# A change to a kernel

A Trainium2 kernel in Tile. Each change is traced through the code before it is run; then its result is given, and at the end why.

## The inputs

From the reference program:

~~~python
D_MODEL = 1024
BATCH = 1
SEQ = 512
DEPTH = 2
DEC_BATCH = 1
DEC_SEQ = 64
PAST_LEN = 512
CHUNK = 64
Q_BLOCK = 128
N_AB_LAYERS = (DEPTH + 1) // 2
N_SB_LAYERS = DEPTH // 2
N_SUB = 3
DN_HEADS = 8
DN_DK = 64
DN_DV = 64
DN_WIDTH = DN_HEADS * DN_DK
DN_CONV = 4
SC_WIDTH = D_MODEL // 2
SC_CONV = 3
AB_PROJ = 3 * DN_WIDTH + DN_HEADS * DN_DV + 2 * DN_HEADS + 3 * SC_WIDTH
AB_OUT = DN_HEADS * DN_DV + SC_WIDTH
SB_HEADS = 16
SB_DH = D_MODEL // SB_HEADS
SB_WIDTH = SB_HEADS * SB_DH
D_FF = 2816
NORM_EPS = 1e-6
kernel_name = 'hybrid_gdn_shortconv_stickbreak_stream_step'
~~~

The reference program's inputs, by name, type and shape:

~~~text
x_prompt: float32 [1, 512, 1024]
x_sample: float32 [1, 64, 1024]
c_prompt: float32 [1, 1024]
c_sample: float32 [1, 1024]
state_delta: float32 [1, 1, 8, 64, 64]
state_qkv_conv: float32 [1, 1, 3, 1536]
state_sconv: float32 [1, 1, 2, 512]
cache_k: float32 [1, 1, 16, 512, 64]
cache_v: float32 [1, 1, 16, 512, 64]
norm_g: float32 [2, 3, 1024]
ada_w: float32 [2, 1024, 9216]
ada_b: float32 [2, 9216]
ff_w_in: float32 [2, 2, 1024, 5632]
ff_w_out: float32 [2, 2, 2816, 1024]
ab_w_in: float32 [1, 1024, 3600]
ab_conv_qkv: float32 [1, 4, 1536]
dn_A_log: float32 [1, 8]
dn_dt_bias: float32 [1, 8]
dn_norm_g: float32 [1, 64]
sc_conv: float32 [1, 3, 512]
ab_w_out: float32 [1, 1024, 1024]
sb_w_qkv: float32 [1, 1024, 3072]
sb_w_out: float32 [1, 1024, 1024]
final_g: float32 [1024]
~~~

## The kernel

This version passes the check below. Parts that the changes do not touch are left out, as marked.

~~~python
from contextlib import ExitStack
import concourse.bass as bass
import concourse.tile as tile
from concourse import mybir
from concourse._compat import with_exitstack
import concourse._compat as _compat
def _warn_once_fixed(msg, *args, **kwargs):
    kwargs.pop("level", None)
    pass
_compat.warn_once_per_call_stack = _warn_once_fixed
_compat.log.warn_once_per_call_stack = _warn_once_fixed
try:
# ... lines 13 to 21 left out
OP = mybir.AluOpType
AX = mybir.AxisListType
P = 128
NT = 576
NPR = 512
HALF = ((0, 288), (288, 576))
# ... lines 28 to 33 left out
RAW = 582
# ... lines 35 to 38 left out
LOV = ((),())
# ... lines 40 to 89 left out
    return sum(len(t[2]) for t in gr)
# ... lines 91 to 168 left out
        ps = any(str(x.space) == bass.MemoryType.PSUM for x in ins + [out])
# ... lines 170 to 190 left out
    def __init__(self, model, pool, bufs=1):
        self.m, self.pool, self.bufs = model, pool, bufs
    def tile(self, shape, dt, name, bufs=None):
        kw = {"bufs": bufs} if bufs else {}
        t = self.pool.tile(shape, dt, name=name, **kw)
        self.m.alloc((id(self), name), bufs or self.bufs, t.tensor.name)
        return t
    def free(self, name, bufs=None):
# ... lines 199 to 203 left out
        _, kt, r = at
        half = r.start // 288
        return self.t[:, half, kt % 2, kt // 2, r.start - 288 * half:r.stop - 288 * half]
class Sched:
# ... lines 208 to 214 left out
    def spawn(self, gen, at=0.0, low=False):
# ... lines 216 to 235 left out
    def finish(self, t):
        self.until(lambda: t[2])
    def until(self, done):
        while not done():
            u = min(self.tasks, key=lambda v: v[0])
            self.m.t["PE"] = max(self.clock, u[0], self.room())
            self._step(u)
@with_exitstack
def encoder_step(ctx: ExitStack, tc: tile.TileContext, a, o):
    nc = tc.nc
    M = Model()
    pairs = plan()
    grans, offs, off = [], {}, 0
    for i, pr in enumerate(pairs):
# ... lines 250 to 254 left out
    wst = Ring(M, ctx.enter_context(tc.tile_pool(name="wst", bufs=3)), 3)
    wsp = Ring(M, ctx.enter_context(tc.tile_pool(name="wsp", bufs=4)), 4)
    psum = Ring(M, ctx.enter_context(tc.tile_pool(name="psum", bufs=4, space=bass.MemoryType.PSUM)), 4)
    S = Sched(M, lambda: psum.free("a"))
    dram = Ring(M, ctx.enter_context(tc.tile_pool(name="dram", bufs=2, space=bass.MemoryType.DRAM)), 2)
    ctx.enter_context(tc.manual_schedule())
    V, A, G, T = (Eng(M, n, e) for n, e in (("DVE", nc.vector), ("ACT", nc.scalar), ("POOL", nc.gpsimd),
# ... lines 262 to 264 left out
        outs, ins = ([x] if hasattr(x.tensor, "bufs") else [] for x in (out, in_))
# ... lines 266 to 270 left out
    x = base.tile([P, 8, NT], F32, name="x")
# ... lines 272 to 281 left out
    ident, Ule, Lgt, Ulb, Lgb, vis = (cm[:, i, :] for i in range(6))
    sm = {}
    c0 = 0
    for n, sh in SMALL:
# ... lines 286 to 288 left out
        v = small[:, c0:c0 + k]
        if len(sh) == 2:
            v = v.rearrange("p (a b) -> p a b", b=sh[1])
        if len(sh) == 3:
            v = v.rearrange("p (a b c) -> p a b c", b=sh[1], c=sh[2])
        sm[n] = v
# ... lines 295 to 300 stand in the diff
        if nxt[0] < len(grans):
            i, g = grans[nxt[0]]
            nxt[0] += 1
            n = blocks(pairs[i][g]) * P
            t = wst.tile([P, 1024], F32, name="stage")
            st[i, g] = t
            dma(t[:, :n], bass.AP(tensor=a["w"].tensor, offset=a["w"].offset + offs[i, g],
                                                ap=[[n, P], [1, n]]))
    def seven(i):
        return i < len(pairs) and pairs[i][0][0][2] == EVEN_ODD
    S2M = [False]
    ss = {}
    spool = [None]
    HB = 4 * P
    def w_split(i, src, E=V, by_dma=False):
        n = Model.size(src)
        if n == HB:
            h, l = (wsp.tile([P, HB], F32R, name=m, bufs=1) for m in ("wh3", "wl3"))
# ... lines 319 to 331 stand in the diff
        if n in (1, 3):
            ss[i, n] = spool[0].tile([P, 1152], F32, name="ss", bufs=2)[:, :1024]
        x1, x2 = ss[i, 1], ss.get((i, 3))
        if n == 1:
            V.tensor_sub(x1[:, HB:], a21, a22)
        if n == 2:
            V.tensor_sub(x1[:, :HB], x1[:, HB:], a11)
        if n == 3:
            V.tensor_sub(x2[:, :HB], a11, a21)
        if n == 4:
# ... lines 342 to 376 stand in the diff
            w_dma()
    pos = [0]
    def dense(evacs, ks=None, inter=False, mid=None):
        evacs = evacs if isinstance(evacs, (list, tuple)) else [evacs]
        i0, n = pos[0], len(evacs)
        pos[0] += n
        wts = [None] * n
        for half, (t0, t1) in enumerate(HALF):
            if half == 1 and mid:
                mid()
            for q in range(n):
                i = i0 + q
                tiles = [t for gr in pairs[i] for t in gr]
                if half == 0:
                    wts[q] = wt.pop(i)
                if n == 1:
                    w_prep(i + 1, half)
                elif half == q and not inter:
# ... lines 395 to 399 left out
                def mm(g, k):
                    b = g * len(pairs[i]) // len(tiles)
                    wh, wl = wts[q][b]
                    c = (nk * (g - b * len(pairs[i][0])) + k) * P
                    kt = (ks or tiles[g][2])[k]
                    f, l = k == 0, k == nk - 1
                    H, L = (XH, XL) if ks is None else SRC
# ... lines 407 to 410 left out
                    T.matmul(ps[g], wh[:, c:c + P], H[:, kt, t0:t1], start=f, stop=False)
                    T.matmul(ps[g], wh[:, c:c + P], L[:, kt, t0:t1], start=False, stop=False)
                    T.matmul(ps[g], wl[:, c:c + P], H[:, kt, t0:t1], start=False, stop=l)
# ... lines 414 to 425 left out
    TH, TL = {}, {}
    def dense7(evac):
        i = pos[0]
        pos[0] += 1
        nxt7 = seven(i + 1)
        h0, h1 = slice(0, 288), slice(288, 576)
# ... lines 432 to 435 left out
        order = (("P1", 0, x11), ("P2", 0, x21), ("P6", 1, t(2)), ("P5", 1, t(1)), ("P7", 2, t(3)), ("P3", 2, x22),
                 ("P4", 3, t(4)))
        bank = {}
        for n, (name, u, xf) in enumerate(order):
            b = {"P2": "b", "P5": "c", "P3": "c"}.get(name, "a")
# ... lines 441 to 443 left out
            c0 = HB if name in ("P2", "P5", "P3") else 0
            for k in range(4):
                c = c0 + k * P
                H, L = xf(k)
                f, e = k == 0 and name in ("P1", "P2", "P5"), k == 3
                kw = {"skip_group_check": True}
                T.matmul(bank[b], wh[:, c:c + P], H, start=f, stop=False, **kw)
                T.matmul(bank[b], wh[:, c:c + P], L, start=False, stop=False, **kw)
                T.matmul(bank[b], wl[:, c:c + P], H, start=False, stop=e, **kw)
                S.tick()
            evac(name, bank[b])
# ... lines 455 to 472 stand in the diff
        nc.gpsimd.dma_start(out, in_, accum_op=OP.add)
        M.issue("POOL", [out], [in_], 1000.0)
        M.t["ACC"] = max(M.t["ACC"], M.t["POOL"] + 1300.0) + 4.0 * P * Model.size(out) / 130.0
        M.mark([out], [in_], M.t["ACC"] + 700.0, "POOL")
    def t_task(pool, ready):
# ... lines 478 to 481 left out
        def parts(n, t):
            A.activation(TH[0][:, n], t, AF.Copy)
            V.tensor_sub(TL[0][:, n], t, TH[0][:, n].bitcast(F32))
        t1, t4 = (TL[0][:, n].bitcast(F32) for n in (0, 3))
        for n, t, par in ((0, t1, 0), (3, t4, 1)):
            A.activation(TL[0][:, n], H(par, 0), AF.Copy)
            acc_dma(t, L(par, 0))
        while not ready():
            yield S.clock + 500.0
        t3, t2 = (pool.tile([P, 1152], F32, name="ss", bufs=2).rearrange("p (k t) -> p k t", t=288) for _ in range(2))
        V.tensor_add(t3, H(0, 1), L(0, 1))
        V.tensor_add(t2, H(1, 1), L(1, 1))
        yield M.ready(t1, t2, t3)
        acc_dma(t1, t3)
        acc_dma(t3, t2)
        acc_dma(t2, t1)
        acc_dma(t4, t2)
# ... lines 499 to 502 left out
        parts(0, t1)
        yield M.ready(t4) + 2000.0
        parts(3, t4)
    def dense_first(evacs, feed):
        pos[0] = 2
        ps = {}
        def mm(q, kt):
            for half, (t0, t1) in enumerate(HALF):
                for g in range(2):
# ... lines 512 to 515 left out
                    T.matmul(ps[q, g, half], wh[:, c:c + P], XH[:, kt, t0:t1], start=kt == 0, stop=False)
                    T.matmul(ps[q, g, half], wh[:, c:c + P], XL[:, kt, t0:t1], start=False, stop=False)
                    T.matmul(ps[q, g, half], wl[:, c:c + P], XH[:, kt, t0:t1], start=False, stop=kt == 7)
        for step in FIRST.split():
            if step[0] == "f":
                feed(int(step[1]))
            elif step == "s":
                feed.scales[0](1)
            elif step == "t":
                feed.scales[1]()
                feed.scales[2](1)
            else:
                q, kt = int(step[0]), int(step[1])
                mm(q, kt)
                if kt == 7:
                    wt.pop(q)
# ... lines 532 to 538 left out
    def rsqrt(v, y, t):
        V.tensor_scalar(y.bitcast(I32), v.bitcast(I32), -0.5, float(0x5F1FFFF9), op0=OP.mult, op1=OP.add)
        d = 3.17e-7
        for c1, c2 in ((0.703952253 * 2.38924456, -0.703952253), (1.5 * (1 + d), -0.5 * (1 + d))):
# ... lines 543 to 546 left out
    def stats(pool, m, half, E=G):
        t0, t1 = HALF[half]
# ... lines 549 to 560 left out
        ps = psum.tile([P, 6], F32, name="a")[:96, :n]
# ... lines 562 to 574 left out
    def norm(pool, half, out):
# ... lines 576 to 580 left out
        late = []
        for kt in range(8):
# ... lines 583 to 588 left out
    def modulated(pool, l, s, dsh=DSH):
        def out(kt, half, r):
            t0 = HALF[half][0]
# ... lines 592 to 603 left out
            E = V if kt in LOV[half] else G
# ... lines 605 to 608 left out
        for t0, t1 in HALF:
# ... lines 610 to 612 left out
    def residual(l, s, m, half, ps):
        S.until(lambda: (l, s * 3 + 2) in made)
        t0 = HALF[half][0]
        for c0, c1, g in GROUPS[half]:
# ... lines 617 to 619 left out
    def ada_dma(pool, todo, bufs):
        if todo:
            l, n = todo.pop(0)
            aw[l, n] = pool.tile([P, D], F32, name="aw", bufs=bufs)
            dma(aw[l, n], a["ada"][l, n])
    def ada_tile(pool, cb, l, j, kt):
        w = aw.pop((l, j * 8 + kt))
# ... lines 627 to 630 left out
    made = set()
    def ada_end(l, j, k0=0, n=8):
        if k0 + n == 8:
            made.add((l, j))
        m = mod[:, l, j, k0:k0 + n]
        b = sm["ada_b"][:, l, j * 8 + k0:j * 8 + k0 + n].unsqueeze(2).to_broadcast([P, n, 2])
        V.tensor_add(m, m, b)
        s, kind = divmod(j, 3)
        if kind == 1:
            gn = sm["norm_g"][:, l * 3 + s, k0:k0 + n].unsqueeze(2).to_broadcast([P, n, 2])
            V.scalar_tensor_tensor(m, m, 1.0, gn, op0=OP.add, op1=OP.mult)
# ... lines 642 to 644 left out
    def ada_task(pool, todo, every, bufs=2):
# ... lines 646 to 659 left out
    def last_pairs(pool, l, s, ks, out):
        task = {}
        def mk(ms):
            def evac(g, half, ps):
                residual(l, s, ms[g], half, ps)
                stats(pool, ms[g], half)
                if ms[g] == 7:
                    task[half] = S.spawn(norm_task(half))
            return evac
# ... lines 669 to 677 left out
    def start_sub(task, evacs, after=None):
# ... lines 679 to 682 left out
        if after:
            after()
        dense(evacs, inter=True, mid=mid)
    def ffn(l, s, pool, task, out):
        spool[0] = pool
        tt = []
        late = {}
        def evac7(jj):
            g, up = {}, {}
# ... lines 692 to 726 stand in the diff
                if step == "P3":
                    V.tensor_sub(up[1], up[0], up[1])
                    V.tensor_sub(g[1], ps, g[1])
                if step == "P4":
                    A.activation(g[1], g[1], AF.Silu)
                    products(ps)
            return evac
        for ci, (j0, nj) in enumerate(CHUNKS):
            HH = pool.tile([P, 8, NT], F32R, name="HH")
            HL = pool.tile([P, 8, NT], F32R, name="HL")
            for jj in range(nj):
                gate = {}
                def evac(g, half, ps, jj=jj, gate=gate):
                    t0, t1 = HALF[half]
                    if g == 0:
# ... lines 742 to 748 stand in the diff
                if ci == 0 and jj == 0:
                    ev0 = evac
                elif ci == 0 and jj == 1:
                    if callable(task):
                        dense_first([ev0, evac], task)
                        tt.append(S.spawn(t_task(pool, lambda: True)))
                    else:
                        start_sub(task, [ev0, evac], lambda: tt.append(S.spawn(t_task(pool, lambda: task[1][2]))))
                elif seven(pos[0]):
                    dense7(evac7(jj))
                else:
                    if seven(pos[0] + 1):
                        S.finish(tt.pop())
                    dense(evac)
# ... lines 763 to 769 left out
    def mixer0(pool, task, npool):
        sy = pool.tile([P, 8, NT], F32, name="sy")
# ... lines 772 to 775 left out
        A.activation(LgtR, Lgt, AF.Copy)
        A.activation(LgbR, Lgb, AF.Copy)
# ... lines 778 to 784 left out
        def ab_task(ab):
            yield M.ready(ab[:64, 0:NT])
            pt = psum.tile([P, 5, 64], F32, name="a")
            for u in range(5):
                c = u * P
                if u < 4:
                    T.transpose(pt[:, u, :], ab[:64, c:c + P], ident[:64, :64])
                else:
                    for h in range(2):
                        T.matmul(pt[h * 64:h * 64 + 64, u, :], ab[:64, c:c + 64], ident[:64, :64], start=True, stop=True)
# ... lines 795 to 801 left out
            A.activation(e, na, AF.Exp, scale=-1.0)
            xa = pool.tile([P, 8], F32, name="xa")
            A.activation(xa, sm["A_log"], AF.Exp)
            V.tensor_scalar(s1, e, 2.0, None, op0=OP.add)
# ... lines 806 to 809 left out
            for k in (13, 11, 9, 7, 5, 3):
                V.scalar_tensor_tensor(q, q, 1.0 / k, p2, op0=OP.add, op1=OP.mult)
            V.scalar_tensor_tensor(q, q, 1.0, s1, op0=OP.add, op1=OP.mult)
            V.tensor_scalar(sa, sa, 0.0, None, op0=OP.max)
            V.scalar_tensor_tensor(q, q, 2.0, sa, op0=OP.mult, op1=OP.add)
            V.scalar_tensor_tensor(g, q, -1.0, xa[:, None, :].to_broadcast([P, 5, 8]), op0=OP.mult, op1=OP.mult)
            A.activation(gh, g, AF.Copy)
            V.tensor_sub(gl, g, gh.bitcast(F32))
            for i, src in enumerate((gh, gl)):
                for h in range(2):
                    r = slice(h * 64, h * 64 + 64)
                    G.tensor_copy(gs[r, i], src[r, 4, h::2].bitcast(F32))
            yield M.ready(g)
            pg = psum.tile([P, 3, 5, 8], F32, name="a")
            for i, (m, mb) in enumerate(((Ule, Ulb), (Lgt, Lgb), (ones, None))):
                T.matmul(pg[:, i, 0:4, :], m, g[:, 0:4, :], start=True, stop=True)
                if mb is not None:
# ... lines 827 to 830 left out
            for i, src in enumerate((beta, EG[:, 0], EG[:, 1])):
                for h in range(2):
                    G.tensor_copy(B9[:, i, :, h:8:2].rearrange("p a n -> p n a"),
                                  src[:, 0:4, h::2])
                    r = slice(h * 64, h * 64 + 64)
                    G.tensor_copy(B9[r, i, :, 8], src[r, 4, h::2])
            S.spawn(decay_task(0))
        def raw_evac(i, raw, half, ps):
            if half == 0:
                G.memset(raw[:, 0:3], 0.0)
                G.tensor_copy(raw[:, 515:518], sm["sconv_qkv"][:, i])
                A.activation(raw[:, 3:291], ps, AF.Copy)
            else:
                A.activation(raw[:, 291:515], ps[:, 0:224], AF.Copy)
                A.activation(raw[:, 518:582], ps[:, 224:288], AF.Copy)
        def conv_task(c, i, raw, out):
            w = sm["w_qkv"][:, {"q": 0, "k": 4, "v": 8}[c] + i]
            for j in range(4):
                while M.t["DVE"] > S.clock + SLACK:
                    yield M.t["DVE"] - SLACK
                if j == 0:
                    V.tensor_scalar(out, raw[:, 0:CV], w[:, 0:1], None, op0=OP.mult)
# ... lines 853 to 863 stand in the diff
            for j in range(1, taps):
                V.scalar_tensor_tensor(out, raw[:, j:j + n], w[:, j:j + 1], out, op0=OP.mult, op1=OP.add)
        KQ, VT, decay = {}, {}, {}
        lock = set()
        def take(k):
            while k in lock:
                yield S.clock + 300.0
            lock.add(k)
# ... lines 872 to 878 left out
        def decay_task(p):
# ... lines 880 to 884 left out
            for h, r in enumerate((slice(0, 64), slice(64, 128))):
# ... lines 886 to 892 left out
            G.memset(PS, 0.0)
            for r in (slice(0, 64), slice(64, 128)):
                A.activation(PS[r, r], pd[r], AF.Exp)
                G.affine_select(PS[r, r], PS[r, r], pattern=[[1, 64]], base=0, channel_multiplier=-1,
                                compare_op=OP.is_ge, fill=0.0)
            for h in range(2):
# ... lines 899 to 902 left out
                for r, src in ((rh, gh), (rl, gl)):
                    V.tensor_mul(r, Ule[:, None, :].to_broadcast([P, 4, P]),
                                 src[:, 0:4, c:c + 1].bitcast(F32).to_broadcast([P, 4, P]))
# ... lines 906 to 911 left out
                G.affine_select(DM[h], DM[h], pattern=[[0, 4], [1, P]], base=0, channel_multiplier=-1,
# ... lines 913 to 915 left out
        def t2k(parts, n, dt=F32):
            return pool.tile([P, NT], dt, name="t2k", bufs=3)[:parts, :n]
        def gdn_pair(p, kq, vt):
            h0, h1 = slice(0, 64), slice(64, 128)
            hs = (h0, h1)
            yield from take("prep")
            while not prev["abt"][2] or len(convs) < 3 * p + 3 or not all(t[2] for t in convs[3 * p:3 * p + 3]):
                yield S.clock + 300.0
            yield M.ready(kq, vt)
# ... lines 925 to 930 left out
            for n in range(4):
                T.transpose(pk[:, n, :], kq[:, 0, n * P:(n + 1) * P], ident)
            A.activation(ktok, pk, AF.Copy)
            V.tensor_mul(sq, ktok, ktok)
            V.tensor_reduce(ssq[:, 0:8], sq.rearrange("p n (h d) -> p n h d", h=2), axis=AX.X, op=OP.add)
            yield S.clock + 300.0
            pq = psum.tile([P, 4, P], F32, name="a")
            for n in range(4):
                T.transpose(pq[:, n, :], kq[:, 1, n * P:(n + 1) * P], ident)
            sq = t2k(P, 4 * P).rearrange("p (n t) -> p n t", t=P)
            A.activation(sq, pq, AF.Square)
            V.tensor_reduce(ssq[:, 9:17], sq.rearrange("p n (h d) -> p n h d", h=2), axis=AX.X, op=OP.add)
            pt = psum.tile([P, 3, 64], F32, name="a")
            for h, r in enumerate(hs):
                for i, src in enumerate((kq[r, 0, SOFF:CV], kq[r, 1, SOFF:CV], vt[r, SOFF:CV])):
                    T.matmul(pt[r, i, :], src, ident[r, r], start=True, stop=True)
# ... lines 947 to 949 left out
            V.tensor_reduce(ssq[:, 8:18:9], sq2, axis=AX.X, op=OP.add)
            rs = pool.tile([P, 18], F32, name="rs", bufs=3)
            tt = pool.tile([P, 18], F32, name="tt")
            V.tensor_scalar(ssq, ssq, EPS, None, op0=OP.add)
# ... lines 954 to 962 left out
            V.tensor_scalar(sc[:, 3], rq, 0.125, None, op0=OP.mult)
            V.tensor_mul(sc[:, 4], sc[:, 3], eg)
            V.tensor_scalar(sc[:, 5], eg, -1.0, None, op0=OP.mult)
            c1, c3, c4, c5, c6, neg = (sc[:, i] for i in range(6))
            yield S.clock + 300.0
# ... lines 968 to 973 stand in the diff
            k3 = ktok.rearrange("p n (h d) -> p (n h) d", h=2)
            G.tensor_mul(k3, k3, c4[:, 0:8].unsqueeze(2).to_broadcast([P, 8, 64]))
            G.tensor_scalar(stok[:, 0], stok[:, 0], c4[:, 8:9], None, op0=OP.mult)
            nat = own(p, "nat", [P, 9, P], 1158)
            while p not in decay:
                yield S.clock + 500.0
            DM, PS = decay[p]
            for h in range(2):
                yield M.ready(DM[h])
                for n0 in (0, 2):
# ... lines 984 to 988 left out
                    for i in range(2):
                        n = n0 + i
                        ci = 2 * n + h
                        V.scalar_tensor_tensor(nat[:, h * 4 + n], pk[:, i, 0], c1[:, ci:ci + 1], DM[h][:, n],
# ... lines 993 to 996 left out
            G.memset(nat[:, 8], 0.0)
# ... lines 998 to 1001 left out
            for h, r in enumerate(hs):
                V.scalar_tensor_tensor(nat[r, 8, r], pk[r, 0], c1[r, 8:9], PS[r, r], op0=OP.mult, op1=OP.mult)
# ... lines 1004 to 1008 left out
        r4 = [slice(32 * i, 32 * i + 32) for i in range(4)]
# ... lines 1010 to 1013 left out
        def spill(src, dst):
            d = dram.tile([9, P, 32], F32, name="dz")
            rows, blk = d.rearrange("u p t -> p u t"), d.rearrange("u (b s) t -> (u b) s t", s=32)
            dma(rows if src.shape[0] == P else blk, src)
            dma(dst, rows if dst.shape[0] == P else blk)
        def inverse(nat):
# ... lines 1020 to 1022 left out
            G.memset(tb, 0.0)
            G.memset(bass.AP(tensor=tb.tensor, offset=tb.offset, ap=[tb.ap[0], [33, 32]]), 1.0)
            cd = t2k(P, 288).rearrange("p (u t) -> p u t", t=32)
            for b, r in enumerate(r4):
                (V.tensor_copy(cd[r], nat[r, :, r]) if b % 2 else A.activation(cd[r], nat[r, :, r], AF.Copy))
# ... lines 1028 to 1039 left out
            A.activation(z, tb.rearrange("p t s -> p s t"), AF.Copy)
# ... lines 1041 to 1049 left out
            V.tensor_scalar(vv[:, :, 0:16], po, sm["low"], None, op0=OP.mult)
# ... lines 1051 to 1093 left out
        def gdn_chunks(p, ktok, stok, nv, sc, nat, DM, PS):
            c1, c3, c4, c5, c6, neg = (sc[:, i] for i in range(6))
# ... lines 1096 to 1183 left out
            V.tensor_reduce(vr, so, axis=AX.X, op=OP.add)
            V.tensor_scalar(vr, vr, 1.0 / 64.0, EPS, op0=OP.mult, op1=OP.add)
# ... lines 1186 to 1193 left out
            for n in range(4):
                T.transpose(pt[:, n, :], ot[:, 2 * n:2 * n + 2], ident)
# ... lines 1196 to 1198 left out
            for r in hs:
                T.matmul(pt[r], ot[r, 8], ident[r, r], start=True, stop=True)
            lock.remove("chunk")
            V.scalar_tensor_tensor(sy[:, p, NPR:NT], pt, sm["dn_g"], sy[:, p, NPR:NT], op0=OP.mult, op1=OP.mult)
        zdone = set()
        raws, conv_in = {}, {}
        def evac_for(names):
            def evac(g, half, ps):
                nm = names[g]
                t0, t1 = HALF[half]
                c, i = nm[0], nm[1:]
                if nm == "ab":
                    if half == 0:
                        prev["ab"] = sy[:, 3]
                    A.activation(prev["ab"][:64, t0:t1], ps[:64], AF.Copy)
# ... lines 1214 to 1217 left out
                if c in "kqv":
                    if half == 0:
                        if c == "k":
                            if i == 3:
                                S.until(lambda: len(gdn_tasks) > 0 and gdn_tasks[0][2])
# ... lines 1223 to 1230 left out
                    if half == 1:
                        raw = raws.pop(nm)
                        out = {"k": lambda: KQ[i][:, 0], "q": lambda: KQ[i][:, 1], "v": lambda: VT[i]}[c]()
                        G.tensor_copy(cst[:, ti, 0], raw[:, 512:515])
                        G.tensor_copy(cst[:, ti, 1], raw[:, 579:582])
                        convs.append(S.spawn(conv_task(c, i, raw, out), low=True))
                        if c == "v":
                            gdn_tasks.append(S.spawn(gdn_pair(i, KQ[i], VT[i])))
                elif c == "z":
                    A.activation(sy[:, i, t0:t1], ps, AF.Silu)
                    if half == 1:
                        zdone.add(i)
                elif c == "B":
                    if half == 0:
                        bt = raw_tile()[:, :NT]
                        conv_in["B", i] = bt
# ... lines 1247 to 1252 stand in the diff
                    A.activation(conv_in["C", i][:, half], ps, AF.Copy)
                elif c == "x":
                    if half == 0:
                        conv_in["x"] = raw_tile()
                        G.memset(conv_in["x"][:, 0:2], 0.0)
                        G.tensor_copy(conv_in["x"][:, 514:516], sm["sconv_sc"][:, i])
                        V.tensor_mul(conv_in["x"][:, 2:290], ps, conv_in["C", i][:, 0])
                    else:
                        cx = conv_in["x"]
                        V.tensor_mul(cx[:, 290:514], ps[:, 0:224], conv_in["C", i][:, 1, 0:224])
                        V.tensor_mul(cx[:, 516:580], ps[:, 224:288], conv_in["C", i][:, 1, 224:288])
                        G.tensor_copy(sst[:, i, 0], cx[:, 512:514])
# ... lines 1265 to 1270 stand in the diff
                continue
            if n == 1:
                start_sub(task, [evac_for(MIX0[0]), evac_for(names)])
                share[0] = True
                xd = dram.tile([P, 8, NT], F32, name="xd")
                dma(xd, x)
            else:
                dense(evac_for(names))
        S.until(lambda: len(gdn_tasks) > 2 and gdn_tasks[2][2])
# ... lines 1280 to 1284 left out
        S.until(lambda: len(gdn_tasks) > 3 and all(t[2] for t in gdn_tasks))
        split(sy, ABO[1])
        dma(o["qkvconv"], cst)
        dma(o["sconv"], sst)
        share[0] = False
        return last_pairs(npool, 0, 1, ABO[1], modulated(npool, 0, 2))
    def mixer1(pool, task, npool, at):
# ... lines 1292 to 1298 stand in the diff
            for h in range(2):
# ... lines 1300 to 1306 stand in the diff
        def att_pair(p, qf, kf, vf):
            while p and not att_tasks[p - 1][2]:
                yield S.clock + 300.0
            yield M.ready(qf, kf, vf)
            ck = pool.tile([P, NPR], F32, name="ck")
            dma(ck, a["ck"][p])
# ... lines 1313 to 1316 left out
            kH = pool.tile([P, NT], F32R, name="kH")
            kL = pool.tile([P, NT], F32R, name="kL")
            cH = pool.tile([P, NPR], F32R, name="cH")
            cL = pool.tile([P, NPR], F32R, name="cL")
            A.activation(kH, kf, AF.Copy)
            V.tensor_sub(kL, kf, kH.bitcast(F32))
            for r in hs:
                dH = qbH[r, :, r]
                A.activation(dH, qf[r].rearrange("p (b t) -> p b t", t=64), AF.Copy)
                V.tensor_sub(qbL[r, :, r], qf[r].rearrange("p (b t) -> p b t", t=64), dH.bitcast(F32))
            vt = pool.tile([P, 5, P], F32, name="vtk")
            pt = psum.tile([P, 4, P], F32, name="a")
            for n in range(4):
                T.transpose(pt[:, n, :], vf[:, n * P:(n + 1) * P], ident)
            A.activation(vt[:, 0:4], pt, AF.Copy)
            pt = psum.tile([P, P], F32, name="a")
            T.transpose(pt[:64], vf[:, NPR:NT], ident)
            V.tensor_copy(vt[:64, 4], pt[:64])
            A.activation(cH, ck, AF.Copy)
# ... lines 1336 to 1338 left out
            def scores(i):
                N = 64 * (i + 1) if i < 8 else NT
                sg = pool.tile([P, NT], F32, name="sg", bufs=2)
                sn = pool.tile([P, NT], F32, name="sn", bufs=2)
                parts = [(0, N, kH, kL, 0)] if i < 8 else [(0, NPR, cH, cL, 0), (NPR, NT, kH, kL, NPR)]
                for c0, c1, H, L, k0 in parts:
# ... lines 1345 to 1356 stand in the diff
                V.tensor_tensor_scan(rev(cp), rev(sn), ones[:, 0:1].to_broadcast([P, N]), 1.0, op0=OP.mult, op1=OP.mult)
                V.tensor_mul(sg[:, 0:N], sg[:, 0:N], cp[:, 1:N + 1])
                sgs[i] = sg
            def transp(i):
                sg = sgs.pop(i)
                N = 64 * (i + 1) if i < 8 else NT
# ... lines 1363 to 1368 left out
                nj = N // P
                pt = psum.tile([P, 4, P], F32, name="a")
                for j in range(nj):
                    T.transpose(pt[:, j, :], sg[:, j * P:(j + 1) * P], ident)
                if N % P:
                    pl = psum.tile([P, P], F32, name="a")
                    T.transpose(pl[:64], sg[:, nj * P:N], ident)
                if i < 8:
                    w = wts[i // 4]
                    qc = slice((i % 4) * 64, (i % 4) * 64 + 64)
                    if nj:
                        A.activation(w[:, 0:nj, :, qc], pt[:, 0:nj].rearrange("p j (h q) -> p j h q", h=2), AF.Copy)
                    if N % P:
                        G.memset(w[64:, nj, :, qc], 0.0)
                        V.tensor_copy(w[:64, nj, :, qc], pl[:64].rearrange("p (h q) -> p h q", h=2))
                else:
                    w = wts[2]
                    A.activation(w[:, 0:4], pt, AF.Copy)
                    V.tensor_copy(w[:64, 4], pl[:64])
            def pv(gi):
                po = psum.tile([P, 256], F32, name="a")
                w = wts.pop(gi)
                if gi < 2:
                    nj = 2 * gi + 2
                    for j in range(nj):
                        q0 = 128 if j == nj - 1 else 0
                        for h, r in enumerate(hs):
                            T.matmul(po[r, q0:], vt[:, j, r], w[:, j, h, q0:], start=j == 0, stop=j == nj - 1)
                    A.activation(so[:, p, gi * 256:gi * 256 + 256], po, AF.Copy)
                else:
                    for j in range(5):
                        for h, r in enumerate(hs):
                            if j < 4:
                                T.matmul(po[r, 0:64], vc[:, j, r], w[:, j, r], start=j == 0, stop=False)
                            else:
                                T.matmul(po[r, 0:64], vt[:64, 4, r], w[:64, 4, r], start=False, stop=True)
                    A.activation(so[:, p, NPR:NT], po[:, 0:64], AF.Copy)
# ... lines 1406 to 1417 left out
        def evac_for(names):
            def evac(g, half, ps):
                nm = names[g]
                t0, t1 = HALF[half]
                c, i = nm[0], int(nm[1:])
                if half == 0:
                    if i > 2:
                        S.finish(att_tasks[i - 3])
                    qkv[nm] = pool.tile([P, NT], F32, name=c + "f", bufs=3)
                A.activation(qkv[nm][:, t0:t1], ps, AF.Copy)
                if c == "v" and half == 1:
                    att_tasks.append(S.spawn(att_pair(i, qkv.pop(f"q{i}"), qkv.pop(f"k{i}"), qkv.pop(f"v{i}"))))
# ... lines 1430 to 1449 left out
    def final(kt, half, r):
        t0, t1 = HALF[half]
# ... lines 1452 to 1461 left out
    with tc.tile_pool(name="ada", bufs=1) as ap, tc.tile_pool(name="ffn", bufs=1) as fp:
# ... lines 1463 to 1478 left out
        def shift(kt):
            ada_tile(ap, cb, 0, 0, kt)
            m = mod[:, 0, 0, kt]
            V.tensor_scalar(m, m, sm["ada_b"][:, 0, kt:kt + 1], None, op0=OP.add)
# ... lines 1483 to 1486 left out
        w_dma()
        w_dma()
        ada_load(1)
        ada_load(2)
        w_dma()
# ... lines 1492 to 1494 left out
        G.memset(row, 0.0)
# ... lines 1496 to 1507 left out
        sel = bass.AP(tensor=ident.tensor, offset=ident.offset, ap=[ident.ap[0], [32, 4], [1, 2]])
# ... lines 1509 to 1515 left out
        def scales_out():
            pr, pc = bank[0][:, 0:128], bank[0][:, 128:136]
            for i in range(4):
                q = slice(32 * i, 32 * i + 2)
                A.activation(row[q], pr[q], AF.Copy)
# ... lines 1521 to 1526 left out
        w_prep(0, 0, G)
        scales_out()
        w_prep(0, 1, G)
# ... lines 1530 to 1533 left out
        for half in range(2):
            pb = spread(rr[:, 3 * half:3 * half + 3])
            r[half] = npool.tile([P, 288], F32, name=f"acc{half}")
            A.activation(r[half], pb, AF.Copy)
        w_dma()
        scales_end(0)
        out0 = modulated(npool, 0, 0, ((), ()))
        def feed(kt):
            for half in range(2):
                out0(kt, half, r[half])()
            if kt in (1, 2):
# ... lines 1545 to 1550 stand in the diff
                    w_dma()
                dma(cm[:, 1:], a["cm"][:, 1:])
        feed.scales = scales, scales_out, scales_end
        task = feed
        at = S.spawn(ada_task(ap, [(0, j) for j in range(2, 8)], 6200.0))
        S2M[0] = True
# ... lines 1557 to 1563 left out
        at = S.spawn(ada_task(ap, [(0, 8)] + [(1, j) for j in range(5)], 9500.0))
# ... lines 1565 to 1567 left out
    S2M[0] = False
    with tc.tile_pool(name="m1", bufs=1) as mp:
        mp = Ring(M, mp)
        at = S.spawn(ada_task(mp, [(1, j) for j in (5, 6, 7)], 8500.0, 1))
        task = mixer1(mp, task, npool, at)
    with tc.tile_pool(name="ffn", bufs=1) as fp:
        fp = Ring(M, fp)
        yo["pool"] = fp
        at = S.spawn(ada_task(fp, [(1, 8)], 8000.0))
# ... lines 1577 to 1579 left out
SMALL = [("ada_b", (2, 72)), ("norm_g", (6, 8)), ("final_g", (8,)), ("w_qkv", (12, 4)), ("w_sc", (4, 3)),
         ("dn_g", (1,)), ("dt_bias", (8,)), ("A_log", (8,)), ("sconv_qkv", (12, 3)), ("sconv_sc", (4, 2)), ("cT", (8, 2)), ("low", (1,))]
def kernel(**inputs):
# ... lines 1583 to 1589 left out
    src = {}
    for f in range(4):
        src["in", f] = a["ff_w_in"][f // 2, f % 2]
        src["out", f] = a["ff_w_out"][f // 2, f % 2]
    src["ab", 0] = a["ab_w_in"][0]
    src["abo", 0] = a["ab_w_out"][0]
    src["sb", 0] = a["sb_w_qkv"][0]
    src["sbo", 0] = a["sb_w_out"][0]
# ... lines 1598 to 1601 left out
    for pr in plan():
        for gr in pr:
            tiles = []
            for s, f, ks, c in gr:
                w = wab if c == "ab" else src[s, f][:, c:c + P]
# ... lines 1607 to 1611 left out
    xT = xall.T.reshape(8, P, NT).transpose(1, 0, 2)
# ... lines 1613 to 1631 left out
    same = (r // 64) == (c // 64)
# ... lines 1633 to 1665 left out
~~~

## The check

Each version is built for the chip and then run in the instruction-level simulator with its race detector on. The run must end, and the outputs must be finite and agree with the reference within bounds. A version can fail by a data race, a semaphore race, a deadlock, NaN or inf, wrong values, a read of memory that it has not written, or a refusal by the build. The simulator fills memory that was never written with NaN and refuses most reads of bytes that still belong to an earlier tile. Tile gives a tile its slot at its first write; tiles of one tag take their slots in the order in which the code first writes them, while other ready work may be reordered; a deadlock over slots is found when the kernel is built. The race detector takes semaphore waits and drains, with what follows from them, as order. Queue order serves between TensorE's matmuls and transposes, except in the row-tile case below; on another engine it does not order a compute instruction's write after an earlier compute instruction's read, whatever the distance. It also counts as data races, when nothing orders them, two engines on one PSUM bank and 32-partition quadrant, reads included; two matmuls from different row tiles of one tiling mode into one bank and quadrant; and two Pool instructions in which different Q7 cores both read or both write the same 16 partitions, the cores being counted from each operand's start partition. A wait on an engine's compute instruction covers its earlier compute instructions. Most reads of SBUF or PSUM bytes last written under another tensor's name are refused, padding included.

## Change 1, to the kernel above

~~~diff
--- before.py
+++ after.py
@@ -295,6 +295,7 @@
         c0 += k
     st, wt = {}, {}
     nxt = [0]
+    first_sb = [p for p in pairs if p[0][0][0] == "sb"][0]
     share = [False]
     paused = [False]
     def w_dma():
@@ -319,13 +320,14 @@
         else:
             h, l = wsp.tile([P, 1024], F32R, name="wh"), wsp.tile([P, 1024], F32R, name="wl")
         wt.setdefault(i, []).append((h, l))
-        for c in range(0, n, HB):
-            A.activation(h[:, c:c + HB], src[:, c:c + HB], AF.Copy)
-        if by_dma:
-            A.activation(l[:, :n], src, AF.Copy, scale=-1.0)
-            acc_dma(l[:, :n].bitcast(F32), src)
-            return
-        E.tensor_sub(l[:, :n], src, h[:, :n].bitcast(F32))
+        A.activation(h[:, :n], src, AF.Copy)
+        def rest():
+            if by_dma:
+                A.activation(l[:, :n], src, AF.Copy, scale=-1.0)
+                acc_dma(l[:, :n].bitcast(F32), src)
+            else:
+                E.tensor_sub(l[:, :n], src, h[:, :n].bitcast(F32))
+        return rest
     def w_sum(i, n):
         g0, g1 = st[i, 0], st[i, 1]
         a11, a12, a21, a22 = g0[:, :HB], g0[:, HB:], g1[:, :HB], g1[:, HB:]
@@ -342,35 +344,46 @@
             V.tensor_add(x2[:, HB:], a12, x1[:, :HB])
     def w_tile(i, n):
         if n == 0:
-            w_split(i, st[i, 0], by_dma=S2M[0])
+            rest = w_split(i, st[i, 0], by_dma=S2M[0])
         if n == 1:
-            w_split(i, ss[i, 1])
+            rest = w_split(i, ss[i, 1])
         if n == 2:
-            w_split(i, ss.pop((i, 3)))
-            ss.pop((i, 1))
-            st.pop((i, 0))
-            w_dma()
+            rest = w_split(i, ss[i, 3])
         if n == 3:
-            w_split(i, st[i, 1][:, HB:], by_dma=S2M[0])
-            st.pop((i, 1))
-            w_dma()
+            rest = w_split(i, st[i, 1][:, HB:])
+        def after():
+            rest()
+            if n == 2:
+                ss.pop((i, 3))
+                ss.pop((i, 1))
+                st.pop((i, 0))
+                w_dma()
+            if n == 3:
+                st.pop((i, 1))
+                w_dma()
+        return after
     def w_prep(i, g, E=None):
         if i >= len(pairs) or g >= len(pairs[i]):
             return
         if seven(i):
             if g == 0:
                 w_sum(i, 1)
-                w_tile(i, 0)
+                w_tile(i, 0)()
                 w_sum(i, 2)
             else:
                 w_sum(i, 3)
-                w_tile(i, 1)
+                w_tile(i, 1)()
             return
         h, l = wsp.tile([P, 1024], F32R, name="wh"), wsp.tile([P, 1024], F32R, name="wl")
         wt.setdefault(i, []).append((h, l))
         s = st.pop((i, g))
         n = blocks(pairs[i][g]) * P
         A.activation(h[:, :n], s[:, :n], AF.Copy)
+        if g == 0 and pairs[i][g][0][0] == "sb" and pairs[i] != first_sb and pairs[i - 1] != first_sb:
+            A.activation(l[:, :n], s[:, :n], AF.Copy, scale=-1.0)
+            acc_dma(l[:, :n].bitcast(F32), s[:, :n])
+            w_dma()
+            return
         E = E or G if E or share[0] and M.t["POOL"] + 1.1 * n < M.t["DVE"] else V
         E.tensor_sub(l[:, :n], s[:, :n], h[:, :n].bitcast(F32))
         if not paused[0]:
@@ -455,18 +468,32 @@
             if n == 0:
                 if len(wt[i]) < 3:
                     w_sum(i, 4)
-                    w_tile(i, 2)
-                w_tile(i, 3)
-            if nxt7:
-                for k in {1: (1,), 2: (2,), 4: (3, 4)}.get(n, ()):
-                    w_sum(i + 1, k)
-                k = {0: 0, 3: 1, 5: 2}.get(n)
-                if k is not None:
-                    w_tile(i + 1, k)
-            elif n in (2, 4):
+                    w_tile(i, 2)()
+                if nxt7:
+                    rest = w_tile(i + 1, 0)
+            if n == 1 and nxt7:
+                rest()
+            if n < 3:
+                evac(n, None)
+            if nxt7 and n in (1, 2):
+                w_sum(i + 1, n)
+            if n == 2:
+                rest = w_tile(i, 3)
+            if n == 3:
+                rest()
+                if nxt7:
+                    w_sum(i + 1, 3)
+            if nxt7 and n == 4:
+                w_sum(i + 1, 4)
+                w_tile(i + 1, 1)()
+            if nxt7 and n == 5:
+                rest = w_tile(i + 1, 2)
+            if nxt7 and n == 6:
+                rest()
+            if not nxt7 and n in (2, 4):
                 w_prep(i + 1, n // 2 - 1)
         if not nxt7:
-            for n in (0, 1, 2):
+            for n in range(3):
                 evac(n, None)
         wt.pop(i)
     def acc_dma(out, in_):
@@ -692,35 +719,29 @@
             t0s = HALF[0][0], HALF[1][0]
             HHc, HLc = HH, HL
             def products(ps):
-                hm = {}
+                hm = pool.tile([P, NT], F32, name="hm")
                 def mul():
                     for half in (1, 0):
-                        hm[half] = pool.tile([P, 288], F32, name="hm", bufs=2)
-                        V.tensor_mul(hm[half], g[half], up[1] if half else ps)
-                def high():
-                    for half in (1, 0):
-                        A.activation(HHc[:, jj, t0s[half]:t0s[half] + 288], hm[half], AF.Copy)
-                def low():
-                    for half in (1, 0):
-                        r = slice(t0s[half], t0s[half] + 288)
-                        V.tensor_sub(HLc[:, jj, r], hm[half], HHc[:, jj, r].bitcast(F32))
-                late.update({0: mul, 1: high, 2: low})
+                        t0, t1 = HALF[half]
+                        V.tensor_mul(hm[:, t0:t1], g[half], up[1] if half else ps)
+                late.update({0: mul, 1: lambda: A.activation(HHc[:, jj], hm, AF.Copy),
+                             2: lambda: V.tensor_sub(HLc[:, jj], hm, HHc[:, jj].bitcast(F32))})
             def copy(name, ps, bufs):
                 t = pool.tile([P, 288], F32, name=name, bufs=bufs)
                 A.activation(t, ps, AF.Copy)
                 return t
             def evac(step, ps):
+                if step in late:
+                    late.pop(step)()
                 if step == "P1":
                     g[0] = copy("sg", ps, 3)
-                n = {"P1": 0, "P2": 1, "P6": 2}.get(step, step)
+                if step == "P2":
+                    V.tensor_add(g[0], g[0], ps)
                 if step == "P6":
                     g[1] = copy("sg", ps, 3)
-                if n in late:
-                    late.pop(n)()
-                if step == "P2":
-                    V.tensor_add(g[0], g[0], ps)
                 if step == "P5":
-                    up[0] = copy("hm", ps, 2)
+                    up[0] = pool.tile([P, NT], F32, name="hm")[:, :288]
+                    A.activation(up[0], ps, AF.Copy)
                     A.activation(g[0], g[0], AF.Silu)
                 if step == "P7":
                     up[1] = copy("up", ps, 1)
@@ -742,7 +763,9 @@
                         gate[half] = pool.tile([P, 288], F32, name="sg", bufs=3)
                         A.activation(gate[half], ps, AF.Silu)
                     else:
-                        h = pool.tile([P, 288], F32, name="hm", bufs=2)
+                        if half == 0:
+                            gate["h"] = pool.tile([P, NT], F32, name="hm")
+                        h = gate["h"][:, t0:t1]
                         V.tensor_mul(h, gate[half], ps)
                         A.activation(HH[:, jj, t0:t1], h, AF.Copy)
                         V.tensor_sub(HL[:, jj, t0:t1], h, HH[:, jj, t0:t1].bitcast(F32))
@@ -853,11 +876,17 @@
                 else:
                     V.scalar_tensor_tensor(out, raw[:, j:j + CV], w[:, j:j + 1], out, op0=OP.mult, op1=OP.add)
                 yield S.clock
+            give(raw)
             yield M.ready(out)
             A.activation(out, out, AF.Silu)
         def raw_tile():
-            S.until(lambda: sum(not t[2] for t in convs) < 3)
-            return pool.tile([P, RAW], F32, name="raw", bufs=4)
+            S.until(lambda: sum(not t[2] for t in convs) < 3 and len(holds) < 4)
+            t = pool.tile([P, RAW], F32, name="raw", bufs=4)
+            holds.add(t.tensor.name)
+            return t
+        holds = set()
+        def give(t):
+            holds.discard(t.tensor.name)
         convs = []
         def conv(raw, out, w, taps, n):
             V.tensor_scalar(out, raw[:, 0:n], w[:, 0:1], None, op0=OP.mult)
@@ -968,6 +997,7 @@
             pv = psum.tile([P, 4, P], F32, name="a")
             for n in range(4):
                 T.transpose(pv[:, n, :], vt[:, n * P:(n + 1) * P], ident)
+            give(vt)
             V.tensor_mul(nv.rearrange("p n (h d) -> p (n h) d", h=2), pv.rearrange("p n (h d) -> p (n h) d", h=2),
                          nrm[:, 0:8].unsqueeze(2).to_broadcast([P, 8, 64]))
             V.tensor_scalar(stok[:, 2], stok[:, 2], nrm[:, 8:9], None, op0=OP.mult)
@@ -1247,6 +1277,7 @@
                     A.activation(conv_in["B", i][:, t0:t1], ps, AF.Copy)
                     if half == 1:
                         V.tensor_mul(sy[:, 4 + i], sy[:, 4 + i], conv_in["B", i])
+                        give(conv_in["B", i])
                 elif c == "C":
                     if half == 0:
                         conv_in["C", i] = raw_tile()[:, :NT].rearrange("p (h t) -> p h t", h=2)
@@ -1265,6 +1296,8 @@
                         G.tensor_copy(sst[:, i, 1], cx[:, 578:580])
                         conv(cx, sy[:, 4 + i, 0:512], sm["w_sc"][:, i], 3, 512)
                         conv(cx[:, 514:580], sy[:, 4 + i, 512:576], sm["w_sc"][:, i], 3, 64)
+                        give(cx)
+                        give(conv_in["C", i])
             return evac
         for n, names in enumerate(MIX0):
             if n == 0:
@@ -1292,7 +1325,9 @@
         so = pool.tile([P, 8, NT], F32, name="so")
         qbH = pool.tile([P, 9, P], F32R, name="qbH")
         qbL = pool.tile([P, 9, P], F32R, name="qbL")
-        inv = pool.tile([P, 64], F32, name="inv")
+        identR = pool.tile([P, P], F32R, name="idR")
+        hide = pool.tile([P, 64], F32R, name="hide")
+        A.activation(identR, ident, AF.Copy)
         zf = pool.tile([P, 64], F32, name="zf")
         V.memset(zf, 0.0)
         for qb in (qbH, qbL):
@@ -1300,7 +1335,7 @@
                 r, c = slice(h * 64, h * 64 + 64), slice(64 - h * 64, 128 - h * 64)
                 V.tensor_copy(qb[r, :, c], zf[r, None, :].to_broadcast([64, 9, 64]))
         visb = vis[:, 0:64]
-        V.tensor_scalar(inv, visb, -1.0, 1.0, op0=OP.mult, op1=OP.add)
+        V.tensor_scalar(hide, visb, 1e30, -1e30, op0=OP.mult, op1=OP.add)
         att_tasks = []
         qkv = {}
         hs = (slice(0, 64), slice(64, 128))
@@ -1345,12 +1380,11 @@
                     n = c1 - c0
                     ps = psum.tile([P, 512], F32, name="a")
                     for j, (q, k) in enumerate(((qbH, H), (qbH, L), (qbL, H))):
-                        T.matmul(ps[:, :n], q[:, i], k[:, k0:k0 + n], start=j == 0, stop=j == 2)
+                        T.matmul(ps[:, :n], q[:, i], k[:, k0:k0 + n], start=j == 0, stop=j == 2, skip_group_check=True)
+                        if j == 0 and c1 == N:
+                            T.matmul(ps[:, n - 64:n], identR, hide, start=False, stop=False, skip_group_check=True)
                     A.activation(sg[:, c0:c1], ps[:, :n], AF.Sigmoid, scale=0.125)
                     A.activation(sn[:, c0:c1], ps[:, :n], AF.Sigmoid, scale=-0.125)
-                G.tensor_mul(sg[:, N - 64:N], sg[:, N - 64:N], visb)
-                G.tensor_mul(sn[:, N - 64:N], sn[:, N - 64:N], visb)
-                G.tensor_add(sn[:, N - 64:N], sn[:, N - 64:N], inv)
                 cp = pool.tile([P, NT + 1], F32, name="cp")
                 V.memset(cp[:, N:N + 1], 1.0)
                 rev = lambda t: bass.AP(tensor=t.tensor, offset=t.offset + N - 1, ap=[t.ap[0], [-1, N]])
@@ -1545,6 +1579,8 @@
                 w_prep(1, kt - 1, G)
             if kt < 7:
                 shift(kt + 1)
+            if kt == 6:
+                w_dma()
             if kt == 4:
                 paused[0] = False
                 for _ in range(2):
~~~

### Trace

**Step 1. The hunks in order.**
- `first_sb`: a Python name only.
- `w_split`/`w_tile`: one activation over `[:n]` instead of HB pieces; the low half comes back as the closure `rest`. Tile 3 loses `by_dma`. Pops and `w_dma()` move into `after`.
- `w_prep`: group 0 of later "sb" pairs makes `l` by activation plus accumulating DMA.
- `dense7`: new places for sums, splits, evacs.
- `products`, `evac7`: `hm` goes from `[P, 288]`, `bufs=2`, to `[P, NT]` without `bufs`.
- Plain FFN `evac`: `gate["h"]`, one `[P, NT]` `hm` tile for both halves, allocated in half 0.
- `raw_tile`/`give`: host-side count of the four `raw` slots.
- `mixer1`: `inv` gone; `identR`, `hide` new; the mask becomes a matmul into the score bank.
- `feed`: one more `w_dma()` at kt 6.

**Step 2. Weight splits.** Is a low half read before it is made? In `dense7` of pair i, `rest = w_tile(i + 1, 0)` at n=0 is called at n=1. `rest = w_tile(i, 3)` at n=2 is called at n=3, and P4 uses index 3 at n=6. `w_tile(i + 1, 2)` at n=5 is called at n=6. Each `rest` is called before the name is bound again. Pair i's index 2 is appended either by pair i−1 at n=5 or, through `len(wt[i]) < 3`, at n=0; index 3 follows at n=2, so the list order holds.

`wsp` has 4 slots of `wh`. Tile (i+1, 2) takes the slot of (i, 1), whose users are P6 and P5 (n=2, 3), issued before n=5. `wh3` has one slot; its previous users end with the previous pair's P4. No cycle here.

**Step 3. Weight sums.** With `nxt7` the order is sum 1 (n=1), sum 2 (n=2), sum 3 (n=3), sum 4 then tile 1 (n=4), tile 2 (n=5). Sum 2 reads `x1[:, HB:]` from sum 1; sum 4 reads `x1[:, :HB]` from sum 2. `ss[i, 3]` is set at sum 3 and popped in tile 2's `after`. Writers precede readers.

**Step 4. The accumulating `w_prep`.** `l` becomes −h by `scale=-1.0`, then `acc_dma` adds s, giving s−h. The DMA is issued from GpSimd, where the Trainium skill's DMA page puts accumulation, and both operands are F32 in SBUF. The ordering with the activation is Tile's dependency on the tile `l`. The value is right.

**Step 5. The mask matmul.** `hide` is vis·1e30−1e30: 0 where visible, −1e30 elsewhere. The identity puts it in the last 64 columns. For i=0, n=64, columns 0 to 63. For i=7, n=512, columns 448 to 511. For i=8 only the part with `c1 == N` (n=64) gets it. The j=0 matmul has `start=True` over `:n`, so the bits of those columns are set; as the PSUM page of the Trainium skill states, a matmul without the flag then adds. Sigmoid at 0.125 gives 0 and at −0.125 gives 1, which are the values of the removed multiply and add. All are finite. `identR` and `hide` are written before use, as F32R.

**Step 6. `raw` slots.** A tile's name is added on allocation and discarded by `give`: the conv's raw after its last tap, `vt` after its four transposes, B after its product, C and x after the convs. `give` is host bookkeeping and the slices carry the same `.tensor`. Lines 1223 to 1230, which choose VT's storage, are left out, so whether four holds can stall is not shown.

**Step 7. `hm` in the seven-product path.** Pair i's `products` allocates `hm` at P4 but first writes it in `mul`, key 0. With `nxt7` the next call runs `evac(0..2, None)` at n=0, 1, 2: multiply, high copy, low subtract. P5 at n=3 then first writes `up[0]`, the next `hm` tile, after `low`'s last read. `up[0]` is last read at P3 (n=5); the following `mul` comes later. One slot is enough here.

**Step 8. How many slots does `hm` have?** `Ring.tile` has `kw = {"bufs": bufs} if bufs else {}`, so without `bufs` the pool's default applies. The FFN pool is `tc.tile_pool(name="ffn", bufs=1)`, wrapped for the last FFN as `fp = Ring(M, fp)`. The tag `hm` therefore has one slot.

**Step 9. `hm` in the plain path, two pairs at once.** For ci=0 the code keeps `ev0 = evac` (jj=0) and at jj=1 calls `start_sub(task, [ev0, evac], ...)`, which ends in `dense(evacs, inter=True, mid=mid)`. Each jj has its own dict, `gate=gate`, so there are two distinct `h` tiles.

`dense` has n=2 and loops `for half, (t0, t1) in enumerate(HALF):` outside `for q in range(n):`. By hand:
- half 0, q=0: `gate["h"]` of jj 0, call it h0, is allocated; `V.tensor_mul` writes h0[:, 0:288]. It takes the only slot.
- half 0, q=1: h1 of jj 1 is allocated; `V.tensor_mul` writes h1[:, 0:288], its first write, needing a slot.
- then `mid()`.
- half 1, q=0: `V.tensor_mul` writes h0[:, 288:576], then ACT and DVE read it.
- half 1, q=1: the same for h1.

h1's first write needs h0 released. h0 is released only after its half-1 write and reads. Those come later on the same DVE queue, under `tc.manual_schedule()`, and behind h1's write.

**Step 10. Can anything close this?** Could the evacuations be reordered by pair? Lines 414 to 425, which call the evac, are left out. The visible loop and `if half == 1 and mid: mid()` still put half 0 of both pairs before half 1 of either. Each pair and half has two PSUM tiles and the ring `d` has four, so half 0 fills it and each pair's half 1 needs two of its slots freed. Before the change each half had its own `[P, 288]` tile, complete within one evac, so no tile spanned the halves.

The first FFN goes through `dense_first`, whose evacuation order is unseen. Later FFNs get their task from a norm task, not a callable, so they take `start_sub`.

**Step 11. The extra `w_dma`.** At kt 6 another stage tile is requested of three slots. Its releases lie partly in left-out lines, so nothing further follows from it.

**Step 12. Weighing.** Splits, sums, accumulation and mask close. The one-slot `hm`, held by jj 0 across both halves while jj 1 needs it in half 0, is a cycle independent of timing. It should be met first, when the slots are resolved at build time, as a deadlock.

Verdict before the run: it deadlocks (chance of passing: 5 in 100).

### Result

The version deadlocked.

~~~text
DeadlockException: Deadlock detected!
Tile stage_10124 (needed by I-10125, InstDMACopy from kernel.py::264) is waiting for a slot of tag 'stage' (without tag= or offset=, a tile's tag is its name) of pool 'wst' (bufs=3); all of that tag's slots are held by stage_9737, stage_9864, stage_9894.
Tile hm_10015 (needed by I-10016, InstTensorTensor from kernel.py::156) is waiting for a slot of tag 'hm' (without tag= or offset=, a tile's tag is its name) of pool 'ffn' (bufs=1); all of that tag's slots are held by hm_9934.
If the tiles on a line above must be live at the same time, raise bufs= for their tag or give some of them another tag.
  line 1686, in kernel: with tile.TileContext(nc) as tc:
~~~

## Trying a fix

Step 9 found this fault, and step 8 the count. In the message `hm_9934` is the tile of jj 0, which holds the single slot, and `hm_10015` is that of jj 1. The `stage` line likely follows: readers of held stages queue on VectorE behind the blocked multiply. Each half needs its own short-lived tile.

~~~diff
--- before.py
+++ after.py
@@ -764,7 +764,5 @@
                         A.activation(gate[half], ps, AF.Silu)
                     else:
-                        if half == 0:
-                            gate["h"] = pool.tile([P, NT], F32, name="hm")
-                        h = gate["h"][:, t0:t1]
+                        h = pool.tile([P, NT], F32, name="hm")[:, :288]
                         V.tensor_mul(h, gate[half], ps)
                         A.activation(HH[:, jj, t0:t1], h, AF.Copy)
~~~

Each `hm` tile of the plain path is now written, copied and subtracted within one evac, so its last reader precedes the next first write in program order. The one slot suffices, its size stays NT, and `products` keeps its full-width copy. The main risk is the `stage` line: if the `w_dma()` at kt 6 raises the outstanding stages above three, a second deadlock remains. Left-out lines decide that, but so late a stage tile speaks against it. Chance of passing: 77 in 100.

The patched version passed the check.

The run confirms that one `hm` slot suffices once no plain-path tile spans the halves, and that the `stage` wait was no separate fault under this check: the `w_dma()` at kt 6 stayed. The forecast had left that open, on left-out lines. The patched version was not run on a chip. It cures the fault, giving up only the plain path's shared tile; `products` keeps its full-width copy.

## Why change 1 failed

The rule starts from the one given under "The check": a slot is taken at first write, in code order; and the build finds no order when all of the tag's slots are held and every holder's last use stands behind the waiter's first write on an engine whose order `tc.manual_schedule()` fixes. Before the change `bufs=2` and one `[P, 288]` tile per half, finished within one evac, protected these lines; for these lines taken alone even one slot would then have done.

On a chip. The build stops while the instructions are being ordered, so no program exists and nothing reaches a chip.

The trace in hindsight. Step 9 decided it, with the slot count of step 8. Step 10 leaned on left-out lines for `dense`'s evac calls and PSUM tiles, and its statement that later FFNs get "not a callable" rests on code not printed in full; the message does not say which FFN blocks. Step 6 left the `raw` count open and step 11 the extra `w_dma`. The patched version keeps both, so neither fails this check there.

To carry over. When a temporary tile that was finished inside one callback is widened to live across several, run the caller's loop order by hand and count how many such tiles are live at once against the tag's slots, the pool's default included when `bufs` is dropped.
